# A change to a kernel

A Trainium2 kernel in raw Bass. Each change is traced through the code before it is run; then its result is given, and at the end why.

## The inputs

From the reference program:

~~~python
D_MODEL = 2048
BATCH = 1
SEQ = 512
DEPTH = 2
DEC_BATCH = 8
DEC_SEQ = 1
PAST_LEN = 512
PAGE_SIZE = 128
N_META = 16
NORM_EPS = 1e-6
POOL_WIDTH = D_MODEL // 2
POOL_WINDOWS = (2, 4, 8, 16)
POOL_GROUP = POOL_WIDTH // len(POOL_WINDOWS)
POOL_CTX = max(POOL_WINDOWS) - 1
ATTN_WIDTH = D_MODEL // 2
DA_HEADS = 8
DA_VDIM = ATTN_WIDTH // DA_HEADS
DA_QKDIM = DA_VDIM // 2
DA_SCALE = DA_QKDIM ** -0.5
ROT_DIM = DA_QKDIM // 4
ROPE_THETA = 500000.0
LAMBDA_INIT = 0.8 - 0.6 * math.exp(-0.3 * 0)
Q_BLOCK = 128
EVEN_SPLITS = [POOL_WIDTH, 2 * POOL_WIDTH, 2 * POOL_WIDTH + ATTN_WIDTH,
               2 * POOL_WIDTH + 2 * ATTN_WIDTH, 2 * POOL_WIDTH + 3 * ATTN_WIDTH]
EVEN_IN = 2 * POOL_WIDTH + 4 * ATTN_WIDTH
GLA_HEADS = 4
GLA_KW = D_MODEL // 2
GLA_VW = D_MODEL
GLA_KDIM = GLA_KW // GLA_HEADS
GLA_VDIM = GLA_VW // GLA_HEADS
GLA_RANK = 16
GLA_TAU = 16.0
GLA_CHUNK = 64
ODD_SPLITS = [GLA_KW, 2 * GLA_KW, 2 * GLA_KW + GLA_VW, 2 * GLA_KW + 2 * GLA_VW]
~~~

The reference program's inputs, by name, type and shape:

~~~text
x_prompt: float32 [1, 512, 2048]
x_sample: float32 [8, 1, 2048]
cache_k: float32 [40, 128, 8, 128]
cache_v: float32 [40, 128, 8, 128]
state_pool: float32 [8, 15, 1024]
state_gla: float32 [8, 4, 256, 512]
page_table: int32 [8, 4]
meta_tokens: float32 [16, 2048]
pre_norm_0: float32 [2048]
post_norm_0: float32 [2048]
w_in_0: float32 [2048, 6144]
pool_w_0: float32 [4, 256, 256]
pool_scale_0: float32 [1024]
lambda_q1_0: float32 [64]
lambda_k1_0: float32 [64]
lambda_q2_0: float32 [64]
lambda_k2_0: float32 [64]
subln_0: float32 [128]
w_out_0: float32 [2048, 2048]
pre_norm_1: float32 [2048]
post_norm_1: float32 [2048]
w_in_1: float32 [2048, 6160]
gla_wa2_1: float32 [16, 1024]
gla_ba_1: float32 [1024]
gla_norm_1: float32 [512]
w_out_1: float32 [2048, 2048]
~~~

## The kernel

This version passes the check below. Parts that the changes do not touch are left out, as marked.

~~~python
from contextlib import ExitStack
import numpy as np
import concourse.bass as bass
from concourse import mybir
F32 = mybir.dt.float32
F32R = mybir.dt.float32r
I32 = mybir.dt.int32
ALU = mybir.AluOpType
ACT = mybir.ActivationFunctionType
AX = mybir.AxisListType
P = 128
D = 2048
KT = D // P
HC = KT // 2
META, SEQ, NB = 16, 512, 8
TP = META + SEQ
T = TP + NB
TH = T // 2
TT = 4
TAIL = TP - TT * P
TB = T - TT * P
EPS = 1e-6
NH, PAIRS = 8, 4
PAGE, NPG = 128, 4
SCALE = 64 ** -0.5
LAM_INIT = 0.2
CTX = 15
GH, GK, GV, RANK, TAU = 4, 256, 512, 16, 16.0
# ... lines 29 to 36 left out
class Signal:
    def __init__(self, sem, phases, by=1):
        self.sem, self.by, self.start, self.names, start = sem, by, {}, {}, 0
        for phase, names, times in phases:
            self.start[phase], self.names[phase] = start, list(names)
            start += len(names) * times
        self.total = start * by
    def at(self, phase, name, i=0):
        names = self.names[phase]
        return self.sem, (i * len(names) + (self.start[phase] + names.index(name) + 1)) * self.by
    def before(self, phase, name, i=0):
        names = self.names[phase]
        return self.sem, (i * len(names) + (self.start[phase] + names.index(name))) * self.by
PAIR_TILES = ["qA", "kA", "qB", "kB", "vA", "gA", "vB", "gB", "u0", "u1", "p0", "p1"]
PAIR_PLAN = {
# ... lines 52 to 68 stand in the diff
HEAD_OPS = [x for s in range(24) for x in HEAD_PLAN.get(s, "").split()]
PAIR_JOBS = [x for x in PAIR_OPS if x not in [f"S{t}{h}" for t in range(5) for h in "AB"]]
HEAD_JOBS = [x for x in HEAD_OPS if x[0] != "B"]
JOBS = {"pair": PAIR_JOBS, "head": HEAD_JOBS}
# ... lines 73 to 79 stand in the diff
N_HEAD = N_LR + 1
N_OUT1 = N_HEAD + len(HEAD_TILES) * GH
N_END = N_OUT1 + KT
X_IN0, X_OUT0, X_IN1, X_OUT1 = 0, KT, 2 * KT, 3 * KT
def constants():
# ... lines 85 to 93 left out
    pos = np.concatenate([np.arange(TP), np.full(NB, 512)]).astype(np.float64)
# ... lines 95 to 114 left out
def build(nc, A, O, n_both, n_first, n_second):
    y_prompt, y_sample, k_prompt, v_prompt, pool_prompt, gla_prompt, k_sample, v_sample, pool_sample, gla_sample = O
    ctx = ExitStack()
    with ctx:
# ... lines 119 to 128 left out
        mix = sb("mix", [P, KT, T])
# ... lines 130 to 135 left out
        tz = sb("tz", [P, 2, TH])
        te = sb("te", [P, 2, TH])
# ... lines 138 to 168 left out
        full = Signal(s_full, [("pair", PAIR_JOBS, PAIRS), ("head", HEAD_JOBS, GH)])
# ... lines 170 to 173 left out
        def freed_back(phase, job, i):
            sig = free_a if job in BY_ACT[phase] else free_d
            names = sig.names[phase]
            return sig.sem, i * len(names) + (sig.start[phase] + names.index(job) + 1 - len(names))
        def bank_of(phase, job):
            return scratch[JOBS[phase].index(job) % 2]
        class Chain:
            def __init__(self, sem, eng):
                self.sem, self.eng, self.base, self.n, self.i, self.per = sem, eng, 0, 0, None, 0
            def enter(self, i, per):
                self.base += self.n
                self.n, self.i, self.per = 0, i, per
            def leave(self, times):
                assert self.n == self.per, (self.n, self.per)
                self.base += self.per * times
                self.n, self.i = 0, None
            def link(self, ins):
                self.mark(ins)
                self.eng.wait_ge(self.sem, self.value())
# ... lines 193 to 197 left out
        sig = lambda name, *phases, by=1: Signal(sem(name), phases, by)
        score_ready = sig("scores_ready", ("pair", SCORES, PAIRS))
        max_ready = sig("max_ready", ("pair", ATTN, PAIRS))
        exp_done = sig("exp_done", ("credit", "a", 1), ("pair", ATTN, PAIRS))
        pd_ready = sig("pd_ready", ("pair", ATTN, PAIRS))
# ... lines 203 to 209 stand in the diff
        s_qb = [sem("s_qb0"), sem("s_qb1")]
        s_kv = [sem("s_kv0"), sem("s_kv1")]
        s_prod, s_kred = sem("s_prod"), sem("s_kred")
# ... lines 213 to 222 left out
        dq_ready = sig("dq_ready", ("head", chunks, GH))
        dec_ready = sig("decays_ready", ("head", chunks, GH))
        fac_ready = sig("factors_ready", ("head", chunks, GH))
        ed_exp = sig("ed_exp", ("head", chunks[1:], GH))
        ed_ready = sig("ed_ready", ("head", chunks[1:], GH))
# ... lines 228 to 309 left out
        eps, one = stat[:, 0:1], stat[:, 1:2]
# ... lines 311 to 330 left out
        def _(sp):
# ... lines 332 to 338 left out
            sp.dma_start(both[:], A["both"]).then_inc(s_const, 16)
# ... lines 340 to 343 left out
            for name, r, n in (("pre_norm_0", PRE0, 16), ("post_norm_0", POST0, 16), ("pre_norm_1", PRE1, 16),
                               ("post_norm_1", POST1, 16), ("pool_scale_0", PSC, 8), ("gla_ba_1", BA, 8),
                               ("gla_norm_1", GN, 4), ("subln_0", SUBG, 1)):
                sp.dma_start(rows[r:r + n, :], A[name].rearrange("(k p) -> k p", p=P)).then_inc(s_const, 16)
            load(0, 0, w_in0, pair_col(0, 0))
            load(0, 1, w_in0, pair_col(0, 0))
            sp.dma_start(pool_sample[:, 0:CTX - 1, :], A["state_pool"][:, 1:CTX, :]).then_inc(s_store, 16)
            sp.wait_ge(s_xd, 10)
            sp.wait_ge(s_xa, 10)
            sp.dma_start(h_dram[0].rearrange("k p t -> p k t"), mix[:]).then_inc(s_hst, 16)
            sp.wait_ge(s_rstd, 1)
            sp.wait_ge(s_cols, 1)
            sp.dma_start(first[:], A["first"]).then_inc(s_c0, 16)
            sp.dma_start(pages[:], A["page_table"].rearrange("b (o n) -> o (b n)", o=1)).then_inc(s_c0, 16)
            for i, name in enumerate(("lambda_q1_0", "lambda_k1_0", "lambda_q2_0", "lambda_k2_0")):
                sp.dma_start(lam4[:, i, :], A[name].rearrange("(o n) -> o n", o=1).to_broadcast([P, 64])).then_inc(s_c0, 16)
# ... lines 360 to 382 left out
            sp.dma_start(lower[:], A["lower"]).then_inc(s_c1, 16)
# ... lines 384 to 412 left out
        def _(pool):
# ... lines 414 to 418 left out
            def accumulate(r, j, k):
# ... lines 420 to 422 left out
                else:
                    pool.wait_ge(s_acc, r * KT + k)
                    pool.tensor_tensor(acc_of[r][:], acc_of[r][:], sq_of[j], ALU.add).then_inc(s_acc, 1)
# ... lines 426 to 430 left out
            def pair(g):
                for s in range(24):
                    lo(24 * g + s + 2, (s + 2) % 4)
                    for b in range(2 * (s - 11), 2 * (s - 10)) if 11 <= s < 15 else ():
                        pool.wait_ge(s_kv[b % 2], 512 * g + 64 * (b // 2 + 1))
                        pool.wait_ge(s_qb[b % 2], 64 * g + 16 * (b // 2 + 1))
                        pool.tensor_tensor(kv[b % 2][:], kv[b % 2][:], qb[b % 2][:, None, :].to_broadcast([P, NPG, 2 * P]),
                                           ALU.mult).then_inc(s_prod, 1)
# ... lines 439 to 453 left out
            for k in range(KT):
                pool.wait_ge(s_yt, k + 1)
                pool.wait_ge(s_hld[k % 2], 16 * (k // 2 + 1))
                pool.tensor_tensor(mix[:, k, :], mix[:, k, :], hbuf[:, k % 2, :], ALU.add).then_inc(s_hn, 1)
# ... lines 458 to 469 left out
            for k in range(KT):
                pool.wait_ge(s_yt, KT + k + 1)
                pool.wait_ge(s_hld[k % 2], 16 * (KT // 2 + k // 2 + 1))
                pool.tensor_tensor(mix[:, k, :], mix[:, k, :], hbuf[:, k % 2, :], ALU.add).then_inc(s_hn, 1)
        @block.scalar
        def _(act):
            chain = Chain(s_a, act)
# ... lines 477 to 480 left out
            def square(r, j, k, src, ready=None):
                act.wait_ge(s_acc, r * KT + k - 1) if not (isinstance(k, int) and r * KT + k < 2) else None
                act.activation(sq_of[j] if src.shape[1] == T else (tz, te)[j][:], src, ACT.Square).then_inc(s_sq, 1)
            def finish_rms(r):
                act.wait_ge(s_ss, r + 1)
                chain.link(act.activation(rstd[:], score2[:, :, 0:TH], ACT.Ln, scale=1.0 / D, bias=eps))
                act.activation(rstd[:], rstd[:], ACT.Exp, scale=-0.5).then_inc(s_rstd, 1)
# ... lines 488 to 492 left out
            for i in range(1, 20, 2):
# ... lines 494 to 496 left out
                act.copy(mix[:, 4 * kq:4 * kq + 4, tt * P:tt * P + w],
# ... lines 498 to 501 left out
            for k in range(KT):
                act.activation(xhi[:, k, :], mix[:, k, :], ACT.Copy, scale=cols[:, PRE0 + k:PRE0 + k + 1]).then_inc(s_xhi, 1)
                square(0, k % 2, k, mix[:, k, :])
            finish_rms(0)
            split(0, 0, 0)
# ... lines 507 to 515 stand in the diff
                    h, x = 2 * g + hb, "AB"[hb]
                    act.wait_ge(*full.at("pair", "KT0" + x, g))
                    act.wait_ge(s_kout, 32 * g + (16 * hb + 1))
                    act.copy(ktok[:], bank_of("pair", "KT0" + x)[:].rearrange("p (t e) -> p t e", t=TT)).then_inc(s_fa, 1)
                    act.wait_ge(*full.at("pair", "KT1" + x, g))
# ... lines 521 to 528 left out
                def v_rows(hb):
                    h, x = 2 * g + hb, "AB"[hb]
                    act.wait_ge(s_vout[hb], 48 * g + 1)
                    act.wait_ge(*full.at("pair", "VT0" + x, g))
                    act.copy(vtok[hb][:, 0:TT, :], bank_of("pair", "VT0" + x)[:].rearrange("p (t e) -> p t e", t=TT)).then_inc(s_fa, 1)
                    act.wait_ge(*full.at("pair", "VT1" + x, g))
# ... lines 535 to 539 left out
                def exps(t, hb):
                    act.wait_ge(*max_ready.at("pair", f"{t}{'AB'[hb]}", g))
                    if t < TT:
                        n = (t + 1) * P
                        for m in range(2):
                            last = act.activation(prob[:, m, 0:n], score2[:, m, 0:n], ACT.Exp, bias=small[:, 2 + m:3 + m],
                                                  scale=SCALE, accum_out=small[:, 4 + m:5 + m])
                    else:
                        last = act.activation(probw[0:2 * TAIL, 0:TP], score[0:2 * TAIL, 0:TP], ACT.Exp,
                                              bias=small[0:2 * TAIL, 2:3], scale=SCALE, accum_out=small[0:2 * TAIL, 4:5])
# ... lines 550 to 553 left out
                def o_rstd(hb):
                    x, half = "AB"[hb], TP // 2
                    for a in range(2):
                        act.wait_ge(*full.at("pair", f"SS{a}{x}", g))
                        act.activation(pd[:, a * half:(a + 1) * half], bank_of("pair", f"SS{a}{x}")[:, 0:half], ACT.Ln,
                                       scale=1.0 / P, bias=eps).then_inc(s_fa, 1)
                    act.wait_ge(*free_a.at("pair", f"SS1{x}", g))
                    act.activation(pd[:, 0:TP], pd[:, 0:TP], ACT.Exp, scale=-0.5).then_inc(ro_ready.sem, 1)
                def fetch(cache, b, ready):
                    page = [act.value_load(pages[0:1, b * NPG + pg:b * NPG + pg + 1], min_val=0, max_val=PHYS - 1) for pg in range(NPG)]
                    src = [cache[bass.ds(p, 1), :, bass.ds(g * 256, 256)].rearrange("o p d -> p (o d)") for p in page]
                    act.wait_ge(*ready)
                    for pg in range(NPG):
                        act.dma_start(kv[b % 2][:, pg, :], src[pg]).then_inc(s_kv[b % 2], 16)
                def fetch_q(b):
                    act.dma_start(qb[b % 2][:], q_dram[bass.ds(g, 1), b, :].to_broadcast([P, 2 * P])).then_inc(s_qb[b % 2], 16)
                ck = A["cache_k"].rearrange("n p h e -> n p (h e)")
                cv = A["cache_v"].rearrange("n p h e -> n p (h e)")
                for s in range(24):
                    tile = (s + 2) // 2
                    split(n0 + tile, s % 2, tile % 2)
                    if s == 3:
                        act.wait_ge(*free_d.before("pair", BY_DVE["pair"][0], g))
# ... lines 577 to 614 stand in the diff
                        act.copy(utok[0:TB, :], bank_of("pair", "UT")[0:TB, 0:256]).then_inc(s_fa, 1)
                        act.wait_ge(*free_a.at("pair", "UT", g))
# ... lines 617 to 623 stand in the diff
                    if s == 23:
                        act.wait_ge(*full.at("pair", "SN", g))
                        act.activation(small2[:, 16:32], bank_of("pair", "SN")[:, 0:16], ACT.Ln, scale=1.0 / P, bias=eps).then_inc(s_fa, 1)
# ... lines 627 to 635 stand in the diff
                act.wait_ge(s_mix, phase + 1)
                act.wait_ge(s_tile, (N_OUT0 if phase == 0 else N_OUT1) + 2)
                for k in range(KT):
                    act.activation(xhi[:, k, :], mix[:, k, :], ACT.Copy).then_inc(s_xhi, 1)
# ... lines 640 to 661 left out
            for k in range(KT):
                act.wait_ge(s_hn, k + 1)
                act.dma_start(h_dram[1, k], mix[:, k, :]).then_inc(s_hst, 16)
                if k + 2 < KT:
                    fetch_h(0, k + 2)
                act.activation(xhi[:, k, :], mix[:, k, :], ACT.Copy, scale=cols[:, PRE1 + k:PRE1 + k + 1]).then_inc(s_xhi, 1)
# ... lines 668 to 672 left out
            def head(s):
                n0 = N_HEAD + 12 * s
                def decay_logs(j):
# ... lines 676 to 680 left out
                    act.activation(tef, tef, ACT.Ln, bias=one).then_inc(s_ga, 1)
                def decays(c):
# ... lines 683 to 685 left out
                    for j in range(2):
                        for i in range(4 if c < TT else 1):
                            m, ref = (SUB * (i + 1), 4 * c + i) if c < TT else (TAIL, 16)
                            act.activation(ek[:, j, KOFF[i]:KOFF[i] + m], gb[:, j, c0:c0 + m], ACT.Exp,
                                           scale=-1.0 / TAU, bias=refs[:, j, ref:ref + 1])
                        last = act.activation(el[:, j, 0:w], gb[:, j, c0:c0 + w], ACT.Exp, scale=-1.0 / TAU, bias=lastr[:, j, c:c + 1])
                    last.then_inc(dec_ready.sem, 1)
                def decay_start(c):
                    c0, w = c * P, P if c < TT else TAIL
                    act.activation(ed[:, :, 0:w], gb[:, :, c0:c0 + w], ACT.Exp, scale=1.0 / TAU).then_inc(ed_exp.sem, 1)
                def o_rows(c):
                    c0, w = c * P, P if c < TT else TAIL
                    act.wait_ge(*full.at("head", f"OC{c}", s))
                    act.copy(og[:, :, c0:c0 + w], bank_of("head", f"OC{c}")[:, 0:4 * w].rearrange("p (v t) -> p v t", v=4)).then_inc(s_fa, 1)
                def v_rows(j):
                    act.wait_ge(*full.at("head", f"VT0{j}", s))
                    act.copy(gv[:, 0:TT, j * P:(j + 1) * P], bank_of("head", f"VT0{j}")[:].rearrange("p (t e) -> p t e", t=TT)).then_inc(s_fa, 1)
                    act.wait_ge(*full.at("head", f"VT1{j}", s))
                    act.copy(gv[0:TB, TT, j * P:(j + 1) * P], bank_of("head", f"VT1{j}")[0:TB, 0:P]).then_inc(s_fa, 1)
                def fetch_s(b):
# ... lines 706 to 708 left out
                    act.dma_start(sst[i][:], A["state_gla"][b, bass.ds(s, 1)].rearrange("o (j p) v -> p (o j) v", p=P)).then_inc(s_st[i], 16)
# ... lines 710 to 720 left out
                for c in range(24):
# ... lines 722 to 725 left out
                    if c == 4:
                        act.wait_ge(s_refs, s + 1)
                        act.activation(elast[:], lastr[:], ACT.Exp)
                        act.activation(eg[:], gb[:, :, TP:T], ACT.Exp, scale=1.0 / TAU).then_inc(s_last, 1)
# ... lines 730 to 744 left out
                    if c == 16: decays(1)
                    if c in (17, 19, 21, 23):
                        for b in (c - 17, c - 16):
# ... lines 748 to 754 stand in the diff
                            decay_start(c - 16)
                        if c < 20:
                            decays(c - 15)
                    if c == 22:
                        act.wait_ge(*free_d.at("head", "SU41", s))
# ... lines 760 to 762 left out
                            last = act.activation((gq, gk)[v // 2][:, v % 2, 0:TP], og[:, v, 0:TP], ACT.Square)
                        last.then_inc(s_gsq, 1)
                act.wait_ge(*free_d.at("head", "SO", s))
# ... lines 766 to 772 stand in the diff
                    act.activation(r[:, lo_t:hi_t], bank_of("head", f"SS{a}")[:, 0:hi_t - lo_t], ACT.Ln, scale=1.0 / GV, bias=eps).then_inc(s_fa, 1)
                act.wait_ge(*free_a.at("head", "SS2", s))
                act.activation(r, r, ACT.Exp, scale=-0.5).then_inc(ro_ready.sem, 1)
            with act.Fori(0, GH) as s:
                chain.enter(s, HEAD_LINKS_ACT)
                head(s)
                chain.leave(GH)
            act.wait_ge(s_gout, 16 * GH + 1)
            act.wait_ge(s_sout[0], 64 * GH + 1)
            act.wait_ge(s_sout[1], 64 * GH + 1)
# ... lines 783 to 798 left out
        def _(pe):
# ... lines 800 to 803 left out
            def chunk(n, par, kc, x_level):
# ... lines 805 to 807 left out
                pe.wait_ge(s_x, x_level + HC * (kc + 1))
# ... lines 809 to 838 left out
            def pair(g):
# ... lines 840 to 850 left out
                def run(op):
# ... lines 852 to 929 left out
                    elif op == "ST":
                        pe.wait_ge(s_kred, 8 * g + 8)
# ... lines 932 to 947 left out
                    elif op[0] == "V":
                        if op == "V0":
                            pe.wait_ge(*free_d.at("pair", "SD", g))
# ... lines 951 to 1081 left out
        def _(dve):
            chain = Chain(s_vc, dve)
            link = chain.link
            def evac(n, par, dst, scale=None):
# ... lines 1086 to 1089 left out
                else:
                    dve.scalar_tensor_tensor(out=dst, in0=src, scalar=scale, in1=rstd[:], op0=ALU.mult, op1=ALU.mult).then_inc(s_evac, 1)
                dve.wait_ge(s_evac, n + 3)
            def lows(level, scale_col=None):
                for k in range(KT):
                    dve.wait_ge(s_xhi, level + k + 1)
                    if scale_col is None:
                        dve.tensor_tensor(xlo[:, k, :], mix[:, k, :], xhi[:, k, :].bitcast(F32), ALU.subtract).then_inc(s_x, 1)
# ... lines 1098 to 1105 left out
            for i in range(0, 20, 2):
# ... lines 1107 to 1109 left out
                dve.tensor_copy(mix[:, 4 * kq:4 * kq + 4, tt * P:tt * P + w],
# ... lines 1111 to 1118 left out
            dve.tensor_reduce(lam[:, 4:6], lam4[:, 0:3:2, :], AX.X, ALU.add).then_inc(s_lam, 1)
# ... lines 1120 to 1123 left out
            link(dve.tensor_scalar(lam[:, 1:2], lam[:, 0:1], LAM_INIT, -1.0, ALU.add, ALU.mult))
            dve.scalar_tensor_tensor(out=lam[:, 2:3], in0=tmap[:, 1:2], scalar=lam[:, 1:2], in1=tmap[:, 0:1], op0=ALU.mult, op1=ALU.add)
            dve.scalar_tensor_tensor(out=lam[:, 3:4], in0=smap[:, 1:2], scalar=lam[:, 1:2], in1=smap[:, 0:1], op0=ALU.mult, op1=ALU.add)
            link(dve.memset(lam[:, 0:1], 1.0))
            dve.wait_ge(s_rstd, 1)
            dve.wait_ge(s_hst, 16)
            def pair(g):
# ... lines 1131 to 1139 stand in the diff
                    link(dve.tensor_tensor(dst[:], tzf, cos, ALU.mult))
                def rope_end(op, x, dst):
                    for a in range(2):
                        c = slice(a * TH, (a + 1) * TH)
                        dve.wait_ge(*full.at("pair", f"{op}{a}{x}", g))
                        dve.tensor_tensor(te[:, a, :], bank_of("pair", f"{op}{a}{x}")[:, 0:TH], sin[:, c], ALU.mult).then_inc(s_fd, 1)
                        dve.wait_ge(*free_d.at("pair", f"{op}{a}{x}", g))
                        last = dve.tensor_tensor(dst[:, c], dst[:, c], te[:, a, :], ALU.add)
# ... lines 1148 to 1161 left out
                def combine(t, hb):
                    dve.wait_ge(*exp_done.at("pair", f"{t}{'AB'[hb]}", g))
                    if t < TT:
# ... lines 1165 to 1168 left out
                        dve.scalar_tensor_tensor(out=pd[:, 0:n], in0=prob[:, 1, 0:n], scalar=small[:, 9:10], in1=prob[:, 0, 0:n],
                                                 op0=ALU.mult, op1=ALU.add).then_inc(pd_ready.sem, 1)
# ... lines 1171 to 1175 left out
                def probs_out(t, hb):
                    x, buf = "AB"[hb], pdT[(5 * hb + t) % 2]
                    dve.wait_ge(*full.at("pair", f"PT{t}{x}", g))
# ... lines 1179 to 1184 left out
                def output(t, hb):
                    x, w = "AB"[hb], P if t < TT else TAIL
                    dve.wait_ge(*full.at("pair", f"O{t}{x}", g))
                    dve.tensor_copy(oT[:, t * P:t * P + w], bank_of("pair", f"O{t}{x}")[:, 0:w]).then_inc(s_fd, 1)
# ... lines 1189 to 1195 left out
                def key_sums(b):
                    dve.wait_ge(s_prod, 8 * g + b + 1)
                    dve.tensor_reduce(sall[:, :, 4 * b:4 * b + 4], kv[b % 2][:].rearrange("p k (m d) -> p k m d", d=64),
                                      AX.X, ALU.add).then_inc(s_kred, 1)
                def own_key_scores():
# ... lines 1201 to 1203 left out
                    dve.tensor_reduce(small2[0:TB, 0:4], tef[0:TB, 0:2 * P].rearrange("p (m d) -> p m d", d=64), AX.X, ALU.add).then_inc(s_snr, 1)
                def pooled_rows():
                    w = 2 << g
                    dve.wait_ge(*full.at("pair", "SG", g))
                    src = bank_of("pair", "SG")[:, 0:2 * NB * CTX].rearrange("p (b r) -> p b r", r=CTX)
                    dve.tensor_reduce(small[:, 16:32], src[:, :, CTX - (w - 1):CTX], AX.X, ALU.add).then_inc(s_fd, 1)
                def window_means():
                    w = 2 << g
                    dve.wait_ge(*full.at("pair", "UT", g))
                    for j in range(2):
                        u = ub[:, j, 0:META + TP]
                        src, x = u, 1
                        for step in range(g + 1):
                            dst = win[step % 2]
                            link(dve.tensor_tensor(dst[:, 16:], src[:, 16:], src[:, 16 - x:META + TP - x], ALU.add))
# ... lines 1219 to 1225 left out
                        us, t8 = ub[:, j, META + TP:META + T], small[:, 16 + 8 * j:24 + 8 * j]
                        link(dve.tensor_tensor(t8, t8, us, ALU.add))
                        last = dve.scalar_tensor_tensor(out=us, in0=t8, scalar=1.0 / w, in1=us, op0=ALU.mult, op1=ALU.subtract)
                        if j == 0:
                            link(last)
                    last.then_inc(s_d, 1)
                def sample_softmax():
                    dve.wait_ge(*full.at("pair", "ST", g))
                    dve.tensor_copy(sprob[:], bank_of("pair", "ST")[0:4 * NB, :]).then_inc(s_fd, 1)
                    dve.wait_ge(*free_d.at("pair", "ST", g))
                    link(dve.tensor_reduce(small2[0:32, 32:33], sprob[:], AX.X, ALU.max))
                    dve.wait_ge(s_sn, g * 16 + 16)
                    link(dve.tensor_tensor(small2[0:32, 33:34], small2[0:32, 32:33], small2[0:32, 40:41], ALU.max))
                    dve.tensor_scalar(small2[0:32, 34:35], small2[0:32, 33:34], -SCALE, None, ALU.mult).then_inc(max_ready.sem, 1)
                    dve.wait_ge(*exp_done.at("pair", "s", g))
                    link(dve.tensor_tensor(small2[0:32, 37:38], small2[0:32, 35:36], small2[0:32, 36:37], ALU.add))
                    link(dve.reciprocal(small2[0:32, 37:38], small2[0:32, 37:38]))
                    link(dve.tensor_tensor(small2[0:32, 38:39], small2[0:32, 37:38], lam[0:32, 3:4], ALU.mult))
                    link(dve.tensor_tensor(small2[0:32, 39:40], small2[0:32, 38:39], small2[0:32, 36:37], ALU.mult))
                    dve.tensor_scalar(sprob[:], sprob[:], small2[0:32, 38:39], None, ALU.mult)
                    dve.tensor_scalar(enew[:], ssel[0:32, :], small2[0:32, 39:40], None, ALU.mult).then_inc(pd_ready.sem, 1)
                def sample_probs():
                    dve.wait_ge(*full.at("pair", "SD", g))
                    dve.tensor_copy(pds[:], bank_of("pair", "SD")[:, 0:80]).then_inc(s_fd, 1)
                    dve.wait_ge(*free_d.at("pair", "SD", g))
                    link(dve.tensor_tensor(os.rearrange("p (b h) -> p b h", h=2), pds[:, 64:80].rearrange("p (b h) -> p b h", h=2),
                                           vs[:].rearrange("p h b -> p b h"), ALU.mult))
                def sample_values(i):
                    c = slice(4 * i, 4 * i + 4)
                    dve.wait_ge(*full.at("pair", f"V{i}", g))
                    dve.tensor_tensor(os[:, c], os[:, c], bank_of("pair", f"V{i}")[:, c], ALU.add).then_inc(s_fd, 1)
                    dve.wait_ge(*free_d.at("pair", f"V{i}", g))
                def pooled_out(j):
                    k = 2 * g + j
                    for a in range(2):
                        dve.wait_ge(*full.at("pair", f"PO{j}{a}", g))
                        m = mix[:, k, a * TH:(a + 1) * TH]
                        dve.scalar_tensor_tensor(out=m, in0=bank_of("pair", f"PO{j}{a}")[:, 0:TH], scalar=cols[:, PSC + k:PSC + k + 1],
                                                 in1=m, op0=ALU.mult, op1=ALU.mult).then_inc(s_fd, 1)
                def sample_mix():
                    dve.wait_ge(*ro_ready.at("pair", "s", g))
                    link(dve.scalar_tensor_tensor(out=os, in0=os, scalar=cols[:, SUBG8:SUBG8 + 1], in1=small2[:, 16:32], op0=ALU.mult, op1=ALU.mult))
                    m = mix[:, HC + 2 * g:HC + 2 * g + 2, TP:T]
                    link(dve.tensor_tensor(m, m, os.rearrange("p (b h) -> p h b", h=2), ALU.mult))
                for s in range(24):
# ... lines 1271 to 1275 left out
                    if s == 9:
                        evac(n0 + 4, 0, tz[:])
                        link(dve.tensor_copy(vs[:, 0, :], tzf[:, TP:T]))
                    if s == 11:
                        dve.wait_ge(*full.at("pair", "VT1A", g))
                        evac(n0 + 5, 1, tz[:])
                    if s == 12: gate("gA", mix[:, HC + 2 * g, :])
                    if s == 13:
                        evac(n0 + 6, 0, tz[:])
                        link(dve.tensor_copy(vs[:, 1, :], tzf[:, TP:T]))
# ... lines 1286 to 1297 stand in the diff
                        evac(n0 + 10 + (s - 21) // 2, (s - 21) // 2, tz[:])
                    for hb, s0 in ((0, 8), (1, 16)):
                        t = s - s0
                        if 1 <= t <= 5: probs_out(t - 1, hb)
                        if 2 <= t <= 6: output(t - 2, hb)
                        if t == 3: tail_queries(hb)
                        if 0 <= t <= 4:
# ... lines 1305 to 1314 stand in the diff
                        pooled_out(0)
                    if s == 23:
                        sample_mix()
                        mix_head(1)
                        gate("p1", mix[:, 2 * g + 1, :])
                        pooled_out(1)
            for g in range(PAIRS):
                pair(g)
            dve.wait_ge(*free_d.at("pair", "PO11", PAIRS - 1))
            dve.sem_inc(s_mix, 1)
            lows(X_OUT0)
            def out_stage(r, n0, post):
                with dve.Fori(0, KT // 2) as i:
                    for par in range(2):
                        k = 2 * i + par
                        dst = tile_at(mix, k).rearrange("p (a t) -> p a t", a=2)
# ... lines 1331 to 1334 left out
            def add_residual(k):
                dve.tensor_tensor(mix[:, k, :], mix[:, k, :], rstdf, ALU.mult).then_inc(s_yt, 1)
            out_stage(1, N_OUT0, POST0)
            dve.wait_ge(s_rstd, 2)
            def lows_and_sum(k):
# ... lines 1340 to 1346 left out
                else:
                    dve.tensor_tensor(acc[:], acc[:], sq_of[k % 2], ALU.add).then_inc(s_acc, 1)
# ... lines 1349 to 1362 left out
            dve.wait_ge(s_hst, 16 + 16 * KT)
            def head(s):
                n0 = N_HEAD + 12 * s
# ... lines 1366 to 1374 stand in the diff
                        dve.wait_ge(*full.at("head", f"G{j}{a}", s))
                        dve.tensor_scalar(gb[:, j, a * TH:(a + 1) * TH], bank_of("head", f"G{j}{a}")[:, 0:TH],
                                          ba_col(s, j), None, ALU.add).then_inc(s_fd, 1)
# ... lines 1378 to 1381 left out
                def running_sums(j):
# ... lines 1383 to 1385 left out
                    for c in range(TT + 1):
                        w = P if c < TT else TAIL
                        x = gb[:, j, c * P:c * P + w]
                        last = dve.tensor_tensor_scan(x, ones[:, 0:w], x, 0.0, ALU.mult, ALU.add)
# ... lines 1390 to 1405 left out
                def factors(c):
                    c0, w = c * P, P if c < TT else TAIL
                    dve.wait_ge(*dec_ready.at("head", str(c), s))
                    dve.tensor_tensor(eq[:, :, 0:w], eq[:, :, 0:w], gq[:, :, c0:c0 + w], ALU.mult)
                    dve.tensor_tensor(el[:, :, 0:w], el[:, :, 0:w], gk[:, :, c0:c0 + w], ALU.mult)
                    for i in range(4 if c < TT else 1):
                        m = SUB * (i + 1) if c < TT else TAIL
                        x = ek[:, :, KOFF[i]:KOFF[i] + m]
                        last = dve.tensor_tensor(x, x, gk[:, :, c0:c0 + m], ALU.mult)
                    last.then_inc(fac_ready.sem, 1)
# ... lines 1416 to 1419 left out
                def masked(c):
                    w = P if c < TT else TAIL
                    src = bank_of("head", f"SK{c}")
                    dve.wait_ge(*full.at("head", f"SK{c}", s))
# ... lines 1424 to 1428 left out
                def update(c):
                    for j in range(2):
                        dve.wait_ge(*full.at("head", f"SU{c}{j}", s))
# ... lines 1432 to 1434 left out
                        else:
                            dve.scalar_tensor_tensor(out=state[:, j, :], in0=state[:, j, :], scalar=elast[:, j, c:c + 1], in1=src[:],
                                                     op0=ALU.mult, op1=ALU.add).then_inc(s_fd, 1)
                def new_state(b):
                    i = b % 2
                    dve.wait_ge(s_sdec, 8 * s + b + 1)
                    dve.wait_ge(s_vb[i], 64 * s + 16 * (b // 2 + 1))
                    for j in range(2):
                        last = dve.scalar_tensor_tensor(out=sst[i][:, j, :], in0=vb[i][:], scalar=gk[:, j, TP + b:TP + b + 1], in1=sst[i][:, j, :],
                                                        op0=ALU.mult, op1=ALU.add)
                    last.then_inc(s_snew, 1)
                for c in range(24):
                    tile, done_tile = c // 2, c % 2 == 1
                    kind = HEAD_TILES[tile]
                    if done_tile:
# ... lines 1450 to 1452 left out
                        else:
                            if kind in ("v1", "v2", "v3"):
                                dve.wait_ge(*full.at("head", f"VT1{int(kind[1]) - 1}", s))
                            if kind == "g0":
                                dve.wait_ge(*full.at("head", "VT13", s))
                            evac(n0 + tile, par, tz[:])
# ... lines 1459 to 1466 left out
                    if c == 16:
                        factors(0)
                        link(dve.tensor_copy(qd[:, :, 0:NB * NB:NB + 1], gq[:, :, TP:T]))
                        new_state(0)
                        new_state(1)
# ... lines 1472 to 1478 stand in the diff
                            dve.wait_ge(s_last, s + 1)
                            dve.wait_ge(s_gout, 16 * s + 1)
                        update(k)
                        if k < 4:
                            query_decay(k + 1)
# ... lines 1484 to 1493 stand in the diff
                        dve.wait_ge(*full.at("head", "SO", s))
                        dve.wait_ge(*free_a.at("head", "OC4", s))
                        dve.tensor_copy(og[:, :, TP:T], bank_of("head", "SO")[:, 0:4 * NB].rearrange("p (v b) -> p v b", v=4)).then_inc(s_fd, 1)
                gate(3)
                dve.wait_ge(*ro_ready.at("head", "o", s))
                r = ek[:].rearrange("p j t -> p (j t)")[:, 0:T]
                for v in range(4):
                    link(dve.scalar_tensor_tensor(out=og[:, v, :], in0=og[:, v, :], scalar=cols[:, GN + v:GN + v + 1], in1=r, op0=ALU.mult, op1=ALU.mult))
                    m = tile_at(mix, 4 * s + v)
# ... lines 1503 to 1507 left out
            with dve.Fori(0, GH) as s:
                chain.enter(s, HEAD_LINKS)
                head(s)
                chain.leave(GH)
# ... lines 1512 to 1544 left out
~~~

## The check

Each version is built for the chip and then run in the instruction-level simulator with its race detector on. The run must end, and the outputs must be finite and agree with the reference within bounds. A version can fail by a data race, a semaphore race, a deadlock, NaN or inf, wrong values, a read of memory that it has not written, or a refusal by the build. The simulator fills memory that was never written with NaN and refuses most reads of bytes that still belong to an earlier tile.

## Change 1, to the kernel above

~~~diff
--- before.py
+++ after.py
@@ -52,17 +52,17 @@
     2: "RQ0A RQ1A", 4: "RK0A RK1A", 5: "KT0A KT1A", 6: "RQ0B RQ1B",
     8: "RK0B RK1B S0A", 9: "KT0B KT1B PT0A S1A", 10: "VT0A VT1A PT1A O0A S2A", 11: "PT2A O1A S3A",
     12: "PT3A O2A S4A", 13: "PT4A O3A", 14: "O4A VT0B VT1B", 15: "ST SS0A SS1A",
-    16: "SG SD S0B", 17: "PT0B S1B V0", 18: "PT1B O0B S2B V1", 19: "PT2B O1B S3B V2",
-    20: "PT3B O2B S4B V3 UT", 21: "PT4B O3B", 22: "O4B PO00 PO01",
+    16: "S0B SG", 17: "PT0B S1B SD", 18: "PT1B O0B S2B V0", 19: "PT2B O1B S3B V1",
+    20: "PT3B O2B S4B V2 UT", 21: "PT4B O3B V3", 22: "O4B PO00 PO01",
     23: "SN SS0B SS1B PO10 PO11",
 }
-HEAD_LINKS = 22
-HEAD_LINKS_ACT = 4
+HEAD_LINKS = 14
+PAIR_LINKS_ACT, HEAD_LINKS_ACT = 8, 12
 HEAD_TILES = ["v0", "v1", "v2", "v3", "q0", "q1", "k0", "k1", "g0", "g1", "g2", "g3"]
 HEAD_PLAN = {
     1: "G00 G01", 2: "G10 G11 VT00 VT10", 4: "VT01 VT11", 6: "VT02 VT12", 8: "VT03 VT13",
-    16: "SK0 B0 B1", 17: "OC0 SU00 SU01 SK1", 18: "OC1 SU10 SU11 SK2 B2 B3",
-    19: "OC2 SU20 SU21 SK3", 20: "OC3 SU30 SU31 SK4 B4 B5", 21: "OC4 SU40 SU41",
+    16: "SK0 B0 B1", 17: "OC0 SU00 SU01 SK1", 18: "OC1 SU10 SU11 B2 B3 SK2",
+    19: "OC2 SU20 SU21 SK3", 20: "OC3 SU30 SU31 B4 B5 SK4", 21: "OC4 SU40 SU41",
     22: "B6 B7", 23: "SO SS0 SS1 SS2",
 }
 PAIR_OPS = [x for s in range(24) for x in PAIR_PLAN.get(s, "").split()]
@@ -73,7 +73,7 @@
 BY_ACT = {"pair": [j for j in PAIR_JOBS if j[:2] in ("KT", "VT", "SS", "UT", "SN")],
           "head": [j for j in HEAD_JOBS if j[:2] in ("VT", "OC", "SS")]}
 BY_DVE = {p: [j for j in JOBS[p] if j not in BY_ACT[p]] for p in JOBS}
-ATTN = [f"{t}A" for t in range(5)] + ["s"] + [f"{t}B" for t in range(5)]
+ATTN = [f"{t}A" for t in range(5)] + ["0B", "s"] + [f"{t}B" for t in range(1, 5)]
 SCORES = [x for x in ATTN if x != "s"]
 N_OUT0 = len(PAIR_TILES) * PAIRS
 N_LR = N_OUT0 + KT
@@ -203,7 +203,7 @@
         rope_ready = sig("rope_ready", ("pair", ["qA", "kA", "qB", "kB"], PAIRS))
         osq_ready = sig("osq_ready", ("pair", ["A", "s", "B"], PAIRS))
         ro_ready = sig("ro_ready", ("pair", ["A", "s", "B"], PAIRS), ("head", ["o"], GH))
-        gexp_ready = sig("gexp_ready", ("pair", ["gA", "gB", "p0", "p1"], PAIRS), ("head", ["g0", "g1", "g2", "g3"], GH))
+        sigmoid_ready = sig("sigmoid_ready", ("pair", ["gA", "gB", "p0", "p1"], PAIRS), ("head", ["g0", "g1", "g2", "g3"], GH))
         s_qk, s_kout = sem("s_qk"), sem("s_kout")
         s_vout = [sem("s_vout0"), sem("s_vout1")]
         s_sg, s_pw, s_uout = sem("s_sg"), sem("s_pw"), sem("s_uout")
@@ -507,9 +507,11 @@
             split(0, 1, 0)
             act.wait_ge(s_lam, 1)
             act.activation(lam[:, 6:8], lam[:, 4:6], ACT.Exp).then_inc(s_lam, 1)
-            def gate_exp(phase, name, n, i):
+            def sigmoid(phase, name, n, i):
                 act.wait_ge(s_evac, n + 3)
-                act.activation(te[:], tz[:], ACT.Exp, scale=-1.0).then_inc(gexp_ready.sem, 1)
+                chain.link(act.activation(te[:], tz[:], ACT.Exp, scale=-1.0))
+                chain.link(act.activation(te[:], te[:], ACT.Ln, bias=one))
+                act.activation(te[:], te[:], ACT.Exp, scale=-1.0).then_inc(sigmoid_ready.sem, 1)
             def pair(g):
                 n0 = 12 * g
                 def k_rows(hb):
@@ -577,38 +579,38 @@
                         act.dma_start(spool[:], A["state_pool"][:, :, bass.ds(g * 256, 256)].rearrange("b r c -> (b r) c")).then_inc(s_sg, 16)
                         act.dma_start(pw[:], A["pool_w_0"][bass.ds(g, 1)].rearrange("o (c p) d -> p (o c) d", p=P)).then_inc(s_pw, 16)
                     if s == 5: k_rows(0)
+                    if s == 15:
+                        fetch(cv, 0, (s_kred, 8 * g + 7))
+                        fetch(cv, 1, (s_kred, 8 * g + 8))
                     if s == 8:
                         used = free_d.before("pair", BY_DVE["pair"][0], g)
                         fetch(ck, 0, used)
                         fetch(ck, 1, used)
                     if s == 9: k_rows(1)
                     if s == 10: v_rows(0)
-                    if s == 12: gate_exp("pair", "gA", n0 + 5, g)
+                    if s == 12: sigmoid("pair", "gA", n0 + 5, g)
+                    for b in range(2 * (s - 11), 2 * (s - 10)) if 12 <= s < 15 else ():
+                        act.wait_ge(s_prod, 8 * g + b - 1)
+                        fetch_q(b)
+                        fetch(ck, b, (s_kred, 8 * g + b - 1))
                     if s == 14:
                         v_rows(1)
                         o_square(0)
                     if s == 15: o_rstd(0)
-                    if s == 16: gate_exp("pair", "gB", n0 + 7, g)
+                    if s == 16: sigmoid("pair", "gB", n0 + 7, g)
                     if 8 <= s < 13: exps(s - 8, 0)
                     if 16 <= s < 21: exps(s - 16, 1)
                     if s == 10:
                         act.wait_ge(s_qk, 96 * g + 97)
                         fetch_q(0)
                         fetch_q(1)
-                    for b in range(2 * (s - 10), 2 * (s - 9)) if 11 <= s < 14 else ():
-                        act.wait_ge(s_prod, 8 * g + b - 1)
-                        fetch_q(b)
-                        fetch(ck, b, (s_kred, 8 * g + b - 1))
-                    if s == 14:
-                        fetch(cv, 0, (s_kred, 8 * g + 7))
-                        fetch(cv, 1, (s_kred, 8 * g + 8))
-                    if s == 15:
+                    if s == 16:
                         act.wait_ge(*max_ready.at("pair", "s", g))
                         act.activation(sprob[:], sprob[:], ACT.Exp, bias=small2[0:32, 34:35], scale=SCALE, accum_out=small2[0:32, 35:36])
                         act.activation(small2[0:32, 36:37], small2[0:32, 40:41], ACT.Exp, bias=small2[0:32, 34:35], scale=SCALE).then_inc(exp_done.sem, 1)
-                    if 17 <= s < 20:
-                        for b in (2 * (s - 16), 2 * (s - 16) + 1):
-                            fetch(cv, b, full.at("pair", f"V{s - 17}", g))
+                    if 18 <= s < 21:
+                        for b in (2 * (s - 17), 2 * (s - 17) + 1):
+                            fetch(cv, b, full.at("pair", f"V{s - 18}", g))
                     if s == 21:
                         act.wait_ge(*full.at("pair", "UT", g))
                         act.wait_ge(s_uout, 32 * g + 1)
@@ -617,7 +619,7 @@
                         act.dma_start(pool_prompt[0, :, bass.ds(g * 256, 256)], utok[1:TAIL, :]).then_inc(s_uout, 16)
                         act.dma_start(pool_sample[:, CTX - 1, bass.ds(g * 256, 256)], utok[TAIL:TB, :]).then_inc(s_uout, 16)
                     if s == 22:
-                        gate_exp("pair", "p0", n0 + 10, g)
+                        sigmoid("pair", "p0", n0 + 10, g)
                         act.wait_ge(*free_d.at("pair", "V3", g))
                         act.activation(small2[:, 0:16], small[:, 32:48], ACT.Square).then_inc(osq_ready.sem, 1)
                         o_square(1)
@@ -627,9 +629,11 @@
                         act.wait_ge(*free_a.at("pair", "SN", g))
                         act.activation(small2[:, 16:32], small2[:, 16:32], ACT.Exp, scale=-0.5).then_inc(ro_ready.sem, 1)
                         o_rstd(1)
-                gate_exp("pair", "p1", n0 + 11, g)
+                sigmoid("pair", "p1", n0 + 11, g)
             with act.Fori(0, PAIRS) as g:
+                chain.enter(g, PAIR_LINKS_ACT)
                 pair(g)
+                chain.leave(PAIRS)
             for s_out, n in ((s_kout, 32), (s_qk, 96), (s_vout[0], 48), (s_vout[1], 48), (s_uout, 32)):
                 act.wait_ge(s_out, n * PAIRS + 1)
             def mix_hi(phase):
@@ -748,7 +752,7 @@
                             store_s(b)
                         for b in (c - 15, c - 14) if c < 23 else ():
                             fetch_s(b)
-                    if c in (18, 20, 22): gate_exp("head", f"g{(c - 18) // 2}", n0 + 8 + (c - 18) // 2, s)
+                    if c in (18, 20, 22): sigmoid("head", f"g{(c - 18) // 2}", n0 + 8 + (c - 18) // 2, s)
                     if 17 <= c < 22:
                         o_rows(c - 17)
                         if c < 21:
@@ -766,7 +770,7 @@
                 for v in range(4):
                     last = act.activation((gq, gk)[v // 2][:, v % 2, TP:T], og[:, v, TP:T], ACT.Square)
                 last.then_inc(s_gsq, 1)
-                gate_exp("head", "g3", n0 + 11, s)
+                sigmoid("head", "g3", n0 + 11, s)
                 r = ek[:].rearrange("p j t -> p (j t)")[:, 0:T]
                 for a, (lo_t, hi_t) in enumerate(SS_COLS):
                     act.wait_ge(*full.at("head", f"SS{a}", s))
@@ -1131,9 +1135,7 @@
                 n0 = 12 * g
                 os = small[:, 32:48]
                 def gate(name, dst):
-                    dve.wait_ge(*gexp_ready.at("pair", name, g))
-                    link(dve.tensor_scalar(te[:], te[:], 1.0, None, ALU.add))
-                    link(dve.reciprocal(te[:], te[:]))
+                    dve.wait_ge(*sigmoid_ready.at("pair", name, g))
                     link(dve.tensor_tensor(dst, tzf, tef, ALU.mult))
                 def rope_start(n, dst):
                     evac(n, n % 2, tz[:])
@@ -1286,12 +1288,12 @@
                     if s == 15:
                         dve.wait_ge(*full.at("pair", "VT1B", g))
                         evac(n0 + 7, 1, tz[:])
-                        sample_softmax()
+                        key_sums(6)
+                        key_sums(7)
                         mix_head(0)
-                    if s == 16:
-                        pooled_rows()
-                        sample_probs()
-                        gate("gB", mix[:, HC + 2 * g + 1, :])
+                    if 12 <= s < 15:
+                        key_sums(2 * (s - 12))
+                        key_sums(2 * (s - 12) + 1)
                     if s in (17, 19):
                         evac(n0 + 8 + (s - 17) // 2, (s - 17) // 2, ub[:, (s - 17) // 2, META:].rearrange("p (a t) -> p a t", a=2))
                     if s in (21, 23):
@@ -1305,10 +1307,12 @@
                             maxima(t, hb)
                             combine(t, hb)
                     if s == 10: own_key_scores()
-                    if 11 <= s < 15:
-                        key_sums(2 * (s - 11))
-                        key_sums(2 * (s - 11) + 1)
-                    if 17 <= s < 21: sample_values(s - 17)
+                    if s == 16:
+                        pooled_rows()
+                        sample_softmax()
+                        gate("gB", mix[:, HC + 2 * g + 1, :])
+                    if s == 17: sample_probs()
+                    if 18 <= s < 22: sample_values(s - 18)
                     if s == 21: window_means()
                     if s == 22:
                         gate("p0", mix[:, 2 * g, :])
@@ -1366,9 +1370,7 @@
                 def two(buf, j):
                     return buf[:, j, :].rearrange("p (a t) -> p a t", a=2)
                 def gate(v):
-                    dve.wait_ge(*gexp_ready.at("head", f"g{v}", s))
-                    link(dve.tensor_scalar(te[:], te[:], 1.0, None, ALU.add))
-                    link(dve.reciprocal(te[:], te[:]))
+                    dve.wait_ge(*sigmoid_ready.at("head", f"g{v}", s))
                     link(dve.tensor_tensor(tile_at(mix, 4 * s + v), tzf, tef, ALU.mult))
                 def decay_logits(j):
                     for a in range(2):
@@ -1472,7 +1474,6 @@
                         masked(0)
                         distances(1)
                         factors(1)
-                    if c in (18, 20, 22): gate((c - 18) // 2)
                     if 17 <= c < 22:
                         k = c - 17
                         if k == 0:
@@ -1484,10 +1485,11 @@
                             masked(k + 1)
                         if k < 3:
                             distances(k + 2)
-                            factors(k + 2)
                     if c in (18, 20, 22):
                         new_state(c - 16)
                         new_state(c - 15)
+                    if 17 <= c < 20: factors(c - 15)
+                    if c in (18, 20, 22): gate((c - 18) // 2)
                     if c == 23:
                         dve.wait_ge(s_so, 8 * s + 8)
                         dve.tensor_copy(srow, score[0:NB, 0:GV]).then_inc(s_srow, 1)
~~~

### Trace

1. The hunks in order.
- PAIR_PLAN moves SG behind S0B, SD to s=17 and V0..V3 to s=18..21. HEAD_PLAN moves SK2 and SK4 behind the B jobs. HEAD_LINKS goes to 14, HEAD_LINKS_ACT to 12, and PAIR_LINKS_ACT = 8 is new.
- ATTN places "0B" before "s"; this shifts max_ready, exp_done and pd_ready.
- gexp_ready is renamed sigmoid_ready with the same names and order.
- ACT: gate_exp becomes sigmoid with Exp, Ln, Exp on te [P, 2, TH] and two links.
- ACT: page fetches, the sample exponentials and the cv fetches shift (s_kv, s_qb, s_kred, s_prod, sprob, small2). The pair loop gets enter and leave.
- ACT head: the calls are renamed.
- DVE: both gates lose the add and the reciprocal. key_sums moves, sample_softmax moves from s=15 to s=16, sample_probs to s=17 and sample_values to 18..21.
- DVE head: factors and gate move later within a step.

2. Chain counts. The DVE head gate loses two links and runs four times, so 22 - 8 = 14 fits. The ACT head gains 2 * 4, so 4 + 8 = 12 fits. The ACT pair calls sigmoid for gA, gB, p0 and p1, giving 8 links, which is PAIR_LINKS_ACT. The printed pair code has no other `chain.link` on ACT. `leave(PAIRS)` moves the base by 32. The counts agree.

3. Is the sigmoid still right, and is te safe? exp(-ln(1 + exp(-x))) is 1/(1 + exp(-x)). `bias=one` is already used by decay_logs. Each step of the sequence is linked, and the last increments sigmoid_ready, on which `gate` waits before reading tef. DVE rope_end also writes te, but it ran beside the old te exponential under the same evacuation wait `act.wait_ge(s_evac, n + 3)`. The window grows only up to the same signal, and DVE waits for that signal before any later te write in its own queue. Closed.

4. Does the new ATTN order match each producer? ACT at s=16 runs `exps(s - 16, 1)`, which is 0B, and further down waits `max_ready.at("pair", "s", g)` for the sample. DVE at s=16 reaches maxima(0,1) and combine(0,1) before `if s == 16: pooled_rows(); sample_softmax()`. So 0B comes before s on all three signals. For g=0 the ATTN index of 0B is 5 and that of s is 6, so max_ready is 6 and then 7; exp_done has one credit more, 7 and then 8. These orders agree.

5. Does the page pipeline still move? DVE key_sums run 0,1 at s=12, 2,3 at 13, 4,5 at 14 and 6,7 at 15. ACT at s=12 fetches b=2 after s_kred 8g+1 and b=3 after 8g+2, both given by DVE in s=12. DVE's earlier gate("gA") waits on ACT's sigmoid, which stands before those fetches. At s=14, b=6 and b=7 wait for 8g+5 and 8g+6, from key_sums(4) and key_sums(5). At s=15 the cv fetches wait for 8g+7 and 8g+8, and DVE gives those before mix_head(0). PE's `pe.wait_ge(s_kred, 8 * g + 8)` for ST is met there too. No cycle here.

6. The bank jobs around s=15 and 16. PAIR_JOBS omits only the S{t}{h} names, so ST stays. The order is ..., ST, SS0A, SS1A, SG, PT0B, SD. `bank_of` takes the index modulo 2, so ST and SS1A share one scratch bank, while SS0A and SG share the other. BY_DVE in order has ST, SG, PT0B, SD, and s_fd counts in that order. Let F be the s_fd value before ST: `free_d.at("pair","ST")` is F+1 and that of SG is F+2.

7. Does DVE free in that order? At s=16 the new code calls `pooled_rows()` first. It waits `full.at("pair", "SG", g)`, reduces the SG bank, and increments s_fd to F+1. Only then does `sample_softmax()` wait for ST, copy `sprob` from its bank, and increment to F+2. The two increments have changed places. The old code called sample_softmax at s=15, before pooled_rows, so they agreed.

8. Can SG be full before ST is freed? On PE the order is ST, SS0A, SS1A, SG. SS1A writes the bank that holds ST, so PE must be held until ST has been read, which is s_fd = F+1. That PE wait stands in left-out lines. It is needed by the bank rule of step 6, because nothing else orders the SS1A matmul behind the DVE read of ST. The only remaining source of F+1 is pooled_rows, which waits for SG. SG comes after SS1A in PE's queue, and the Trainium skill's TensorE page says matmuls start and complete in program order. The ring is: PE at SS1A waits for s_fd F+1; DVE at pooled_rows waits for full SG; SG stands behind SS1A. Nothing outside the ring increments s_fd, since `.then_inc(s_fd, 1)` is only on DVE bank reads.

9. Does anything stop earlier? DVE at s=15 calls mix_head(0) before it comes to ST. Its body is left out. If it takes ro_ready "A", ACT supplies that from `o_rstd(0)`, which waits for full SS1A, and SS1A waits for ST to be freed at s=16. That would be a cycle too, through ACT, at an earlier call. ACT in either case halts at o_rstd's wait for SS1A. Both routes stop in trip g=0.

10. If PE had no hold on the ST bank, then `dve.wait_ge(*free_d.at("pair","ST", g))` would pass on SG's increment, so the tensor_reduce would read `sprob` with its copy unordered, and SS1A would overwrite ST. That would be a race, but the bank rotation needs the hold.

11. The remaining places. SD at s=17 follows PT0B on PE, and DVE runs probs_out(0,1) before sample_probs. V0..V3 at 18..21 follow O jobs on both sides. The cv fetches for s=18..20 wait on `V{s - 18}`, so b=2..7 replace read buffers. In the head, SK2 behind B2 B3 matches new_state only needing earlier data. The factors and gate orders follow the same waits. `factors` now stands after new_state in program order, and PE's SK2 follows B2 B3, so no ring is seen there.

12. Forecast. The certain fault is the swap of ST and SG on DVE together with SS1A sharing ST's bank. It holds on every schedule in the first pair trip, before any output is finished. The kernel should stop with PE, DVE and ACT waiting on each other.

Verdict before the run: it deadlocks (chance of passing: 3 in 100).

### Result

The version deadlocked.

~~~text
DeadlockException: Deadlock detected!
simulate(): machine quiescent with 7 timeline(s) still parked — deadlock:
  Core 0: PE waits for DVE, DVE waits for ACT, ACT waits for PE.
  The program has branches, so an instruction said to be still to come may never run.
  Core 0: PE is stuck at I-5179 (EventSemaphore, just before kernel.py:805): s_fd (Sem140) is 20 and must be >= 21. DVE I-8540 (TensorReduce, kernel.py:1211) would add 1, but comes 10 instructions after I-8522, where DVE is stuck; 157 more instructions would add to it.
  Core 0: DVE is stuck at I-8522 (EventSemaphore, just before kernel.py:1194): ro_ready (Sem149) is 0 and must be >= 1. ACT I-2460 (Activation, kernel.py:563) would add 1, but comes 3 instructions after I-2456, where ACT is stuck; 3 more instructions would add to it.
  Core 0: ACT is stuck at I-2456 (Activation, kernel.py:560): s_full (Sem139) is 28 and must be >= 29. PE I-4232 (Matmult, kernel.py:805) adds 1 on each pass of its loop, and PE is stuck in that loop at I-5179; 88 more instructions would add to it.
  Core 0: PL is stuck at I-992 (TensorTensor, kernel.py:417): s_hi (Sem111) is 18 and must be >= 19. ACT I-1481 (Activation, kernel.py:480) adds 1 on each pass of its loop, and ACT is stuck in that loop at I-2456; 71 more instructions would add to it.
  Core 0: SP is stuck at I-125 (DMACopy, kernel.py:335): s_lo (Sem112) is 20 and must be >= 21. PL I-884 (TensorTensor, kernel.py:417) adds 1 on each pass of its loop, and PL is stuck in that loop at I-992; 71 more instructions would add to it.
~~~

## Trying a fix

Step 9 names the ring: PE needs `s_fd` 21 (ST freed), DVE `ro_ready` 1, ACT `s_full` 29 (SS1A). The ST copy must precede `mix_head(0)`. Likely same slip: PE runs B2, B4 before SK2, SK4, while DVE runs `masked` before `new_state`; the plan order returns.

~~~diff
--- before.py
+++ after.py
@@ -62,6 +62,6 @@
 HEAD_PLAN = {
     1: "G00 G01", 2: "G10 G11 VT00 VT10", 4: "VT01 VT11", 6: "VT02 VT12", 8: "VT03 VT13",
-    16: "SK0 B0 B1", 17: "OC0 SU00 SU01 SK1", 18: "OC1 SU10 SU11 B2 B3 SK2",
-    19: "OC2 SU20 SU21 SK3", 20: "OC3 SU30 SU31 B4 B5 SK4", 21: "OC4 SU40 SU41",
+    16: "SK0 B0 B1", 17: "OC0 SU00 SU01 SK1", 18: "OC1 SU10 SU11 SK2 B2 B3",
+    19: "OC2 SU20 SU21 SK3", 20: "OC3 SU30 SU31 SK4 B4 B5", 21: "OC4 SU40 SU41",
     22: "B6 B7", 23: "SO SS0 SS1 SS2",
 }
@@ -1232,8 +1232,9 @@
                             link(last)
                     last.then_inc(s_d, 1)
-                def sample_softmax():
+                def sample_scores():
                     dve.wait_ge(*full.at("pair", "ST", g))
                     dve.tensor_copy(sprob[:], bank_of("pair", "ST")[0:4 * NB, :]).then_inc(s_fd, 1)
                     dve.wait_ge(*free_d.at("pair", "ST", g))
+                def sample_softmax():
                     link(dve.tensor_reduce(small2[0:32, 32:33], sprob[:], AX.X, ALU.max))
                     dve.wait_ge(s_sn, g * 16 + 16)
@@ -1291,4 +1292,5 @@
                         key_sums(6)
                         key_sums(7)
+                        sample_scores()
                         mix_head(0)
                     if 12 <= s < 15:
~~~

The copy at s=15 frees ST before DVE waits for `ro_ready`, so SS1A can run, and `s_fd` counts ST before SG again. The rest of the softmax stays behind 0B, as the new ATTN needs. In the head, SK2 and SK4 no longer stand behind jobs that likely need `new_state`. No link or job count changes. The main risk is a left-out wait tied to the old ATTN order or to the earlier `factors`. Chance of passing: 77 in 100.

The patched version passed the check.

The run confirms that with the ST copy at s=15 and the old plan order in HEAD_PLAN the kernel ends with right values; the patched version was not run on a chip. The last two hunks, which split off `sample_scores()` and call it ahead of `mix_head(0)`, cure the reported cycle. The HEAD_PLAN hunk, the first, takes back a part of the change, and no run tested it alone: that B2 and B4 wait for `new_state` is a guess at left-out lines. If the guess holds, the other place to mend was DVE's order, with both `new_state` calls put ahead of `masked(k + 1)`.

## Why change 1 failed

The rule comes from the code and the message: a bank's reader must not stand behind a wait that needs the bank's next job. Before the change, `sample_softmax()` stood ahead of `mix_head(0)` at s=15, so its copy freed ST without any need of ro_ready. The change put the copy at s=16, behind that wait. A chip would hang too, since the debugging page of the Trainium skill names unsatisfiable semaphore waits as a cause of hangs.

The trace in hindsight. Step 9 decided it, resting on left-out bodies that the message bears out.

Step 8, "DVE at pooled_rows waits for full SG": DVE stopped earlier, at ro_ready.

Step 12, "The certain fault is the swap of ST and SG": the swap is not needed. With `sample_softmax()` first at s=16, the copy would still follow `mix_head(0)`.

Step 11, "SK2 behind B2 B3 matches new_state only needing earlier data": at c=18 DVE calls `masked(2)`, which waits for full SK2, before `new_state(2)`. If PE's B2 waits for that state (lines left out), this is a second cycle, which the failing run did not reach. The patched version puts SK2 and SK4 back ahead of the B jobs, so its pass does not show whether the cycle was there.

Steps 6 and 8 inferred PE's hold on the bank; the message confirms it, and settles step 10's doubt.

To carry over. When a change moves the read that frees a rotating scratch bank, list each wait now ahead of it on that engine and check that none needs the job that reuses the bank. When it reorders PE's jobs, compare the other engine's order of waits and increments within the same step.
